# A change to a kernel

A Trainium2 kernel in raw Bass. Each change is traced through the code before it is run; then its result is given, and at the end why.

## The inputs

From the reference program:

~~~python
D_MODEL = 1024
BATCH = 1
SEQ = 512
DEPTH = 1
NSA_HEADS = 16
NSA_KV_GROUPS = 2
NSA_HEADS_PER_GROUP = NSA_HEADS // NSA_KV_GROUPS
NSA_HEAD_DIM = 64
CMP_BLOCK = 32
CMP_STRIDE = 16
CMP_HIDDEN = 256
SLC_BLOCK = 64
SLC_TOPN = 16
WINDOW = 512
Q_BLOCK = 128
ROPE_THETA = 500000.0
ROPE_DIM = NSA_HEAD_DIM // 4
FORCED_SCORE = 1.0e4
RET_HEADS = 8
RET_KEY_DIM = 64
RET_VAL_DIM = 128
RET_CHUNK = 128
RET_ROPE_THETA = 10000.0
D_FF = 2816
EPS = 1e-6
GN_EPS = 1e-5
NEG_INF = -1e30
NSA_Q_W = NSA_HEADS * NSA_HEAD_DIM
NSA_KV_W = NSA_KV_GROUPS * NSA_HEAD_DIM
NSA_GATE_W = 3 * NSA_HEADS
RET_QK_W = RET_HEADS * RET_KEY_DIM
RET_V_W = RET_HEADS * RET_VAL_DIM
IN_WIDTHS = (NSA_Q_W, NSA_KV_W, NSA_KV_W, NSA_KV_W, NSA_KV_W, NSA_KV_W, NSA_KV_W,
             NSA_GATE_W, RET_QK_W, RET_QK_W, RET_V_W, RET_V_W, 2 * D_MODEL)
D_IN = sum(IN_WIDTHS)
CHUNK = 64
SB_HEADS = 8
SB_HEAD_DIM = 64
SB_WIDTH = SB_HEADS * SB_HEAD_DIM
DA_HEADS = 4
DA_HEAD_DIM = 64
N_SUB = 3
NEG = -1e30
def setup_inputs(seed=0):
    out = dict(first_inputs(seed))
    for name, value in second_inputs(seed + 1).items():
        if name != "x":
            out[name + "_2"] = value
    return out
def setup_inputs(seed=0):
    import zlib
    import numpy as np
    out = dict(_drawn_inputs(seed))
    spreads = {}
    factors = {'ffn1_norm': 5.087,
     'mix_norm': 3.817,
     'cmp_pos_emb': 15.469,
     'ret_gn_gain': 22.806,
     'ffn2_norm': 19.424,
     'final_norm': 7.937,
     'b_ada_2': 3.785,
     'da_lambda_q1_2': 64.0,
     'da_lambda_k1_2': 64.0,
     'da_subln_2': 19.064,
     'norm_pre_2': 4.032,
     'norm_post_2': 4.082,
     'da_lambda_q2_2': 8.0,
     'da_lambda_k2_2': 7.623}
    for name, (base, spread) in spreads.items():
        noise = np.random.default_rng([zlib.crc32(name.encode()), seed]).standard_normal(out[name].shape)
        drawn = base * np.exp(spread * noise) if base else spread * noise
        out[name] = __import__('jax').numpy.asarray(drawn.astype(out[name].dtype))
    for name, factor in factors.items():
        out[name] = (out[name] * factor).astype(out[name].dtype)
    return out
~~~

## The kernel

This version passes the check below. Parts that the changes do not touch are left out, as marked.

~~~python
from contextlib import ExitStack, contextmanager
import numpy as np
import concourse.bass as bass
from concourse import mybir
F32 = mybir.dt.float32
F32R = mybir.dt.float32r
BF16 = mybir.dt.bfloat16
ALU = mybir.AluOpType
ACT = mybir.ActivationFunctionType
AX = mybir.AxisListType
P = 128
T = 512
TB = T // P
D = 1024
KD = D // P
FF = 2816
KF = FF // P
EPS = 1e-6
GN_EPS = 1e-5
DH = 64
SCALE = DH ** -0.5
N_CMP = (T - 32) // 16 + 1
UNIT = 1024
RING = 4
LOOKAHEAD = 3
LAMBDA_INIT = 0.8 - 0.6 * 1.0
ADA = 9 * D
ADA_CHUNK = ADA // 8
DOWN_TILES = (8, 8, KF - 16)
VG_W = 2 * P + 48
NEG = -1.0e30
SPANS = {0: (0, T), 1: (T, T - P), 3: (2 * T - P, P), 2: (2 * T, T - 2 * P)}
SPAN_ORDER = (0, 1, 3, 2)
START = 256
class Mark:
    def __init__(self, eng, base, offset, loop):
        self.eng, self.base, self.offset, self.loop = eng, base, offset, loop
class Loop:
    def __init__(self, start, per, names):
        self.start, self.per, self.names, self.i, self.n, self.open = start, per, names, None, 0, True
class Counts:
    def __init__(self, nc, sems, learned):
        self.nc, self.sems, self.count = nc, sems, {e: START for e in sems}
        self.pending, self.seen = {}, {}
        self.learned, self.k, self.loop_now, self.tail = learned, 0, None, None
    def mark(self, eng, instr, name=None):
        instr.then_inc(self.sems[eng], 1)
        self.count[eng] += 1
        lp = self.loop_now
        if lp is None:
            return Mark(eng, self.count[eng], 0, None)
        off = self.count[eng] - lp.start[eng]
        if name:
            lp.names[name] = (eng, off)
        return Mark(eng, lp.start[eng], off, lp)
    def wait(self, on, *marks):
        for m in marks:
            if m is None:
                continue
            if m.loop is None:
                self.need(on, m.eng, None, m.base)
            elif m.loop.open:
                self.need(on, m.eng, m.loop, m.base + m.offset)
            else:
                self.need(on, m.eng, None, m.base + (m.loop.n - 1) * m.loop.per[m.eng] + m.offset)
    def wait_last_turn(self, on, *names):
        lp = self.loop_now or self.tail
        for name in names:
            if lp is None or name not in lp.names:
                continue
            eng, off = lp.names[name]
            if lp.open:
                self.need(on, eng, lp, lp.start[eng] + off - lp.per[eng])
            else:
                self.need(on, eng, None, lp.start[eng] + (lp.n - 1) * lp.per[eng] + off)
    def need(self, on, eng, loop, value):
        mine = (on.engine, eng, loop)
        if self.seen.get(mine, -1) < value:
            self.pending.setdefault(on.engine, {})[mine] = value
            self.seen[mine] = value
    def flush_all(self):
        for on in (self.nc.tensor, self.nc.scalar, self.nc.vector, self.nc.gpsimd, self.nc.sync):
            self.ready(on)
    def ready(self, on):
        for (_, eng, loop), value in self.pending.pop(on.engine, {}).items():
            on.wait_ge(self.sems[eng], value if loop is None else loop.i * loop.per[eng] + value)
        return on
# ... lines 88 to 96 left out
        before = dict(self.seen)
# ... lines 98 to 102 left out
        self.seen = before
# ... lines 104 to 130 left out
class Builder:
# ... lines 132 to 135 left out
    def __init__(self, nc, dram, out, learned, stack):
# ... lines 137 to 139 left out
        sem = lambda name: stack.enter_context(nc.semaphore(name))
# ... lines 141 to 150 left out
    def at(self, name, shape, dtype, offset):
        size = int(np.prod(shape[1:])) * (2 if dtype == BF16 else 4)
        return self.nc.alloc_sbuf_tensor_at(name, list(shape), dtype, offset=offset), offset + size
    def place(self, offset, *specs):
        got = []
        for name, shape, dtype in specs:
            t, offset = self.at(name, shape, dtype, offset)
            offset = (offset + 31) // 32 * 32
            got.append(t)
        assert offset <= self.nc.sbuf_usable_end, (specs[0][0], offset)
        return got, offset
    def pe(self, ins, name=None):
        return self.c.mark("pe", ins, name)
    def act(self, ins, name=None):
        return self.c.mark("act", ins, name)
    def dve(self, ins, name=None):
        return self.c.mark("dve", ins, name)
    def pool(self, ins, name=None):
        return self.c.mark("pool", ins, name)
    def wait(self, on, *marks):
        self.c.wait(on, *marks)
    def barrier(self):
        nc = self.nc
        engs = [("pe", nc.tensor), ("act", nc.scalar), ("dve", nc.vector), ("pool", nc.gpsimd)]
        marks = [self.c.mark(n, e.drain()) for n, e in engs]
        for _, e in engs:
            self.wait(e, *marks)
        self.last_barrier = marks
# ... lines 179 to 195 left out
    def split_unit(self, name, u, i):
# ... lines 197 to 199 left out
        at = (lambda v: v) if i is None else (lambda v: i * per + v)
# ... lines 201 to 203 left out
        self.scalar.activation(self.split[:, s, 0, :], self.raw[:, s, :], ACT.Copy
                             ).then_inc(self.hi_done, 1)
        nc.gpsimd.wait_ge(self.hi_done, at(g + 1))
        self.gpsimd.tensor_tensor(self.split[:, s, 1, :], self.raw[:, s, :],
                                self.split[:, s, 0, :].bitcast(F32), ALU.subtract
                                ).then_inc(self.lo_done, 1)
    def three_passes(self, out, w_at, x_hi, x_lo, slot, first, last, weight_moves=False):
        w_hi, w_lo = self.split[:, slot, 0, w_at], self.split[:, slot, 1, w_at]
        for k, (w, x) in enumerate(((w_hi, x_hi), (w_hi, x_lo), (w_lo, x_hi))):
            lhs, rhs = (x, w) if weight_moves else (w, x)
            mm = self.tensor.matmul(out, lhs, rhs, start=first and k == 0, stop=last and k == 2)
        return mm
    def unit_ready(self, name, u, i):
        g, per = self.plan[name]["unit"] + u, len(self.plan[name]["widths"])
        self.nc.tensor.wait_ge(self.lo_done, RING + g + 1 if i is None else i * per + (RING + g + 1))
        return g % RING
    def unit_result(self, on, name, u, i):
        g, per = self.plan[name]["unit"] + u, len(self.plan[name]["widths"])
        on.wait_ge(self.used, RING + g + 1 if i is None else i * per + (RING + g + 1))
    def phase(self, name, compute, evacuate):
# ... lines 224 to 226 left out
        def turn(i, ahead):
            self.load_units(name, i)
            for u in range(per):
                slot = self.unit_ready(name, u, i)
                compute(u, i, slot).then_inc(self.used, 1)
                if u < ahead:
                    self.split_unit(name, u + LOOKAHEAD, i)
                evacuate(u, i)
# ... lines 235 to 248 left out
        self.c.tail = None
    def load_table(self, tile, src):
        self.scalar.dma_start(tile, src).then_inc(self.table_sem, 16)
        self.tables += 16
    def tables_here(self, *engines):
        for e in engines:
            e.wait_ge(self.table_sem, self.tables)
    def square_into_ssq(self, src, idx, after=()):
# ... lines 257 to 268 left out
    def clear_ssq(self):
        self.ssq_last = self.dve(self.vector.memset(self.ssq[:, :], 0.0))
# ... lines 271 to 296 left out
    def split_pair(self, dst_hi, dst_lo, src, after):
        nc = self.nc
        self.wait(nc.scalar, after)
        h = self.act(self.scalar.activation(dst_hi, src, ACT.Copy))
        self.wait(nc.vector, h)
        return self.dve(self.vector.tensor_tensor(dst_lo, src, dst_hi.bitcast(F32), ALU.subtract))
# ... lines 303 to 316 left out
    def ffn(self, pre, residual):
        nc, c = self.nc, self.c
        def up(u, i, slot):
            if u % 2 == 0:
                c.wait_last_turn(nc.tensor, f"silu{u // 2}")
            else:
                c.wait_last_turn(nc.tensor, f"mul{u // 2}")
            for k in range(KD):
                mm = self.three_passes(self.ps[:, u, :], slice(k * P, (k + 1) * P), self.hs[:, 0, k, :],
                                       self.hs[:, 1, k, :], slot, k == 0, k == KD - 1)
            return mm
# ... lines 328 to 350 left out
        def down(u, i, slot):
            mt, part = u // 3, u % 3
            if part == 0:
                c.wait_last_turn(nc.tensor, f"resid{mt}")
            k0 = sum(DOWN_TILES[:part])
            for k in range(DOWN_TILES[part]):
                mm = self.three_passes(self.ps[:, mt, :], slice(k * P, (k + 1) * P),
                                       self.a_s[:, 0, k0 + k, :], self.a_s[:, 1, k0 + k, :], slot,
                                       k0 + k == 0, k0 + k == KF - 1)
            return mm
        def down_evac(u, i):
            if u % 3 == 2:
                self.unit_result(nc.vector, pre + ".down", u, i)
                residual(u // 3, i, 4)
        self.clear_ssq()
        self.phase(pre + ".down", down, down_evac)
        self.barrier()
    def add_residual(self, scale):
        nc = self.nc
        def residual(mt, i, per_turn):
            k = mt if i is None else i * per_turn + mt
            if i is None:
                k = self.peeled * per_turn + mt
            m = self.dve(self.vector.scalar_tensor_tensor(self.x[:, k, :], self.ps[:, mt, :], scale,
                                                        self.x[:, k, :], ALU.mult, ALU.add), f"resid{mt}")
            self.square_into_ssq(self.x[:, k, :], mt, after=(m,))
        return residual
    def keep_output(self):
        nc = self.nc
        def residual(mt, i, per_turn):
            k = (self.peeled * per_turn + mt) if i is None else i * per_turn + mt
            m = self.dve(self.vector.tensor_copy(self.y[:, k, :], self.ps[:, mt, :]), f"resid{mt}")
            self.square_into_ssq(self.y[:, k, :], mt, after=(m,))
        return residual
# ... lines 385 to 398 left out
    def fm_tile(self, u, slot, bank, src, k_from=0, k_n=KD):
        for k in range(k_n):
            mm = self.three_passes(self.ps[:, bank, :], slice((k_from + k) * P, (k_from + k + 1) * P),
                                   src[0][:, k, :], src[1][:, k, :], slot, k == 0, k == k_n - 1)
        return mm
    def fm_project(self, name, dst, func=ACT.Copy, hook=None):
        nc, c = self.nc, self.c
        def compute(u, i, slot):
            c.wait_last_turn(nc.tensor, f"evac{u}")
            return self.fm_tile(u, slot, u, self.h_parts)
        def evac(u, i):
            t = i * 4 + u
            if u % 2 == 0 or func != ACT.Copy:
                self.unit_result(nc.scalar, name, u, i)
                self.act(self.scalar.activation(dst[:, t, :], self.ps[:, u, :], func), f"evac{u}")
            else:
                self.unit_result(nc.vector, name, u, i)
                self.dve(self.vector.tensor_copy(dst[:, t, :], self.ps[:, u, :]), f"evac{u}")
            if hook:
                hook(u, i)
# ... lines 419 to 422 left out
        def compute(u, i, slot):
            if u == 0 and in_loop:
                c.wait_last_turn(nc.tensor, "tm_act", "tm_dve")
            for kk in range(2):
                k = 2 * u + kk
                for b in range(TB):
                    mm = self.three_passes(self.ps[:, 4 + b, 0:width], slice(kk * width, (kk + 1) * width),
                                           self.hs[:, 0, k, b * P:(b + 1) * P],
                                           self.hs[:, 1, k, b * P:(b + 1) * P], slot,
                                           k == 0, k == KD - 1, weight_moves=True)
            return mm
        def evac(u, i):
            if u == 3:
                self.unit_result(nc.scalar, name, u, i)
                self.unit_result(nc.vector, name, u, i)
                for b in range(TB):
                    for dst, src in parts(b, i, self.ps[:, 4 + b, 0:width]):
                        if b % 2 == 0:
                            self.act(self.scalar.activation(dst, src, ACT.Copy), "tm_act")
                        else:
                            self.dve(self.vector.tensor_copy(dst, src), "tm_dve")
            if hook:
                hook(u, i)
        self.phase(name, compute, evac)
    def ada_chunk(self, chunk, u, i, turn_name):
# ... lines 448 to 474 left out
        if u == 3:
# ... lines 476 to 489 left out
            self.ada_out = self.dve(self.vector.tensor_tensor(self.mod[:, cols], self.ps[:, self.ada_bank, 0:nine],
                                                            self.b_ada[:, cols], ALU.add), "ada_out")
    def rope(self, out, x, perm, cos, sin, bank, scratch, n=T, free=(), after=()):
        nc = self.nc
        self.wait(nc.tensor, *after, *free)
        m = self.pe(self.tensor.matmul(self.ps[:, bank, 0:n], perm, x, start=True, stop=True))
        self.wait(nc.vector, *after, *free)
        a = self.dve(self.vector.tensor_tensor(scratch[:, 0:n], x, cos, ALU.mult))
        self.wait(nc.vector, m, a)
        b = self.dve(self.vector.tensor_tensor(out, self.ps[:, bank, 0:n], sin, ALU.mult))
        self.wait(nc.vector, a, b)
        return self.dve(self.vector.tensor_tensor(out, out, scratch[:, 0:n], ALU.add))
# ... lines 502 to 504 left out
        def keys(s):
            return (s % TB + 1) * P
# ... lines 507 to 542 left out
    def pv(self, s, n, blocks, evacs, taken, v_rows, v_width, take):
        nc, c = self.nc, self.c
        self.wait(nc.tensor, evacs[s])
        if s < 2:
            c.wait_last_turn(nc.tensor, f"take{n - 2 + s}")
        else:
            self.wait(nc.tensor, taken[s - 2])
        out = self.ps[:, 4 + s % 2, 0:v_width]
        for kb in range(blocks):
            mm = self.tensor.matmul(out, self.pt[:, s % 2, kb * P:(kb + 1) * P], v_rows(s, kb),
                                  start=kb == 0, stop=kb == blocks - 1)
        m = self.pe(mm, f"pv{s}")
        self.pv_mark[s % 2] = m
        self.wait(nc.vector, m)
        taken[s] = take(s, out)
    def softmax(self, s, src, keys, free, free_name, scale, name):
        nc, c = self.nc, self.c
        mx, nb = self.small[:, s:s + 1], self.small[:, 16 + s:17 + s]
        m = self.dve(self.vector.tensor_reduce(mx, src, AX.X, ALU.max))
        self.wait(nc.vector, m)
        m = self.dve(self.vector.tensor_scalar(nb, mx, -scale, None, ALU.mult))
        self.wait(nc.scalar, m, free)
        if free_name:
            c.wait_last_turn(nc.scalar, free_name)
            c.wait_last_turn(nc.scalar, f"take{s}")
        return self.act(self.scalar.activation(self.pb[:, s % 2, 0:keys], src, ACT.Exp, bias=nb, scale=scale,
                                             accum_out=self.sums[:, s:s + 1]), name)
    def turn_back(self, src, bank, after):
        nc = self.nc
        self.wait(nc.tensor, *after)
        for b in range(TB):
            mm = self.tensor.transpose(self.ps[:, bank, b * P:(b + 1) * P], src[:, b, :], self.ident[:, :])
        return self.pe(mm, "turned_back")
    def retention(self):
        nc, c = self.nc, self.c
        cos, sin, perm = self.rope_r
# ... lines 579 to 663 left out
    def gate_retention(self, ret_hi, ret_lo, att_hi, att_lo):
        nc, c = self.nc, self.c
        def compute(u, i, slot):
            c.wait_last_turn(nc.tensor, f"silu{u}")
            return self.fm_tile(u, slot, u, self.h_parts)
        def evac(u, i):
# ... lines 670 to 677 left out
            self.wait(nc.vector, m)
            self.dve(self.vector.tensor_tensor(ret_lo[:, t, :], g, ret_hi[:, t, :].bitcast(F32), ALU.subtract),
                     f"lo{u}")
            h = self.act(self.scalar.activation(att_hi[:, t, :], self.pq[:, t, :], ACT.Copy))
            self.wait(nc.vector, h)
            self.dve(self.vector.tensor_tensor(att_lo[:, t, :], self.pq[:, t, :], att_hi[:, t, :].bitcast(F32),
                                               ALU.subtract))
        self.phase("a.in.gr", compute, evac)
    def compress_inputs(self):
        nc = self.nc
        marks = []
        for kv in range(2):
            for g in range(2):
                rows = slice(64 * g, 64 * g + 64)
                tok = self.pq[rows, 8 + kv, :]
                for par in range(2):
                    src = self.shifted(tok, par)
                    out = self.cx[64 * par:64 * par + 64, kv, :, g * N_CMP:(g + 1) * N_CMP]
                    pos = self.pos[rows, par, :].unsqueeze(2).to_broadcast([64, 16, N_CMP])
                    marks.append(self.dve(self.vector.tensor_tensor(out, src, pos, ALU.add)))
        self.wait(nc.scalar, *marks[-1:])
        self.wait(nc.vector, *marks[-1:])
        h = self.act(self.scalar.activation(self.cxs[:, 0, :, :, :].rearrange("p a b c -> p (a b c)"),
                                          self.cx[:, :, :, :].rearrange("p a b c -> p (a b c)"), ACT.Copy))
        self.wait(nc.vector, h)
        m = self.dve(self.vector.tensor_tensor(self.cxs[:, 1, :, :, :].rearrange("p a b c -> p (a b c)"),
                                             self.cx[:, :, :, :].rearrange("p a b c -> p (a b c)"),
                                             self.cxs[:, 0, :, :, :].rearrange("p a b c -> p (a b c)").bitcast(F32),
                                             ALU.subtract))
        self.wait(nc.tensor, m)
    def shifted(self, tok, par):
        ap = tok[:, par:par + 1]
        return bass.AP(ap.tensor, ap.offset, [ap.ap[0], [2, 16], [16, N_CMP]])
    def compress(self):
        nc = self.nc
        def compute(u, i, slot):
            kv, part = u // 4, u % 4
            for jj in range(4):
                j = part * 4 + jj
                for hf in range(2):
                    mm = self.three_passes(self.ps[:, 2 * kv + hf, 0:2 * N_CMP],
                                           slice(jj * 256 + hf * P, jj * 256 + (hf + 1) * P),
                                           self.cxs[:, 0, kv, j, :], self.cxs[:, 1, kv, j, :], slot,
                                           j == 0, j == 15)
            return mm
        def evac(u, i):
            if u == 7:
                self.unit_result(nc.scalar, "a.cmp", u, i)
                for kv in range(2):
                    for hf in range(2):
                        m = self.act(self.scalar.activation(self.hid[:, kv, hf, :], self.ps[:, 2 * kv + hf, 0:2 * N_CMP],
                                                          ACT.Gelu_apprx_tanh))
                self.wait(nc.tensor, m)
                for g in range(2):
                    for hf in range(2):
                        mm = self.tensor.matmul(self.ps[64 * g:64 * g + 64, 4, 0:N_CMP], self.w2[:, 0, hf, :],
                                              self.hid[:, 0, hf, g * N_CMP:(g + 1) * N_CMP],
                                              start=hf == 0, stop=hf == 1)
                    for hf in range(2):
                        mm = self.tensor.matmul(self.ps[0:N_CMP, 5 + g, 0:64],
                                              self.hid[:, 1, hf, g * N_CMP:(g + 1) * N_CMP], self.w2[:, 1, hf, :],
                                              start=hf == 0, stop=hf == 1)
                m = self.pe(mm)
                z = self.dve(self.vector.memset(self.vc[:, :, :], 0.0))
                self.wait(nc.vector, m, z)
                kcopy = self.dve(self.vector.tensor_copy(self.kc_raw[:, :], self.ps[:, 4, 0:N_CMP]))
                for g in range(2):
                    for h in range(2):
                        row = 64 * h + 32 * g
                        v = self.dve(self.vector.tensor_copy(self.vc[row:row + N_CMP, h, 64 * g:64 * g + 64],
                                                             self.ps[0:N_CMP, 5 + g, 0:64]))
                cos, sin, perm = self.rope_n
                self.rope(self.kc[:, :], self.kc_raw[:, :], perm[:, :], self.cmp_cos[:, 0:N_CMP],
                          self.cmp_sin[:, 0:N_CMP], 7, self.scratch, n=N_CMP, after=(kcopy, v))
        self.phase("a.cmp", compute, evac)
    def named(self, name, mark):
        self.recent[name] = mark
        if self.c.loop_now is not None:
            self.c.loop_now.names[name] = (mark.eng, mark.offset)
        return mark
    def after(self, on, *names):
        for name in names:
            if name in self.recent:
                self.wait(on, self.recent[name])
            else:
                self.c.wait_last_turn(on, name)
    def span(self, first, block):
        off, n = SPANS[block]
        return self.ps[:, first + off // T, off % T:off % T + n]
    def split_q(self, src, z, ready):
        nc = self.nc
        self.wait(nc.scalar, ready)
        self.after(nc.scalar, f"q{z}_used")
        hi = [self.act(self.scalar.activation(self.q_parts[64 * r:64 * r + 64, z, r, :], src[64 * r:64 * r + 64, :],
                                              ACT.Copy, scale=SCALE)) for r in range(2)]
        self.wait(nc.vector, *hi)
        for r in range(2):
            own, other = slice(64 * r, 64 * r + 64), slice(64 - 64 * r, 128 - 64 * r)
            m = self.dve(self.vector.scalar_tensor_tensor(
                self.q_parts[other, z, r, :], src[own, :], SCALE,
                self.q_parts[own, z, r, :].bitcast(F32), ALU.mult, ALU.subtract))
        return self.named(f"q{z}_ready", m)
    def split_k(self, src, hi, lo, ready):
        nc = self.nc
        self.wait(nc.scalar, ready)
        for r in range(2):
            own, other = slice(64 * r, 64 * r + 64), slice(64 - 64 * r, 128 - 64 * r)
            m = self.act(self.scalar.activation(hi[own, r, :], src[own, :], ACT.Copy))
            self.act(self.scalar.activation(hi[other, r, :], src[own, :], ACT.Copy))
            self.wait(nc.vector, m)
            last = self.dve(self.vector.tensor_tensor(lo[own, :], src[own, :], hi[own, r, :].bitcast(F32),
                                                      ALU.subtract))
        return last
    def max_scores(self, head, z, r, k_hi, k_lo, bias):
        nc = self.nc
        own = slice(64 * r, 64 * r + 64)
        self.after(nc.tensor, f"q{z}_ready", "max_read")
        for a in SPAN_ORDER:
            b = TB - 1 - a
            n, out = (b + 1) * P, self.span(0, a)
            q = slice(b * P, (b + 1) * P)
            self.tensor.matmul(out, self.q_parts[:, z, r, q], k_hi[:, 0:n], start=True, stop=False)
            self.tensor.matmul(out, self.q_parts[own, z, r, q], k_lo[own, 0:n], start=False, stop=False)
            m = self.named("q_scored", self.pe(bias(out, False, n)))
            if a == SPAN_ORDER[0]:
                self.after(nc.vector, "max_split")
            if a == 1:
                continue
            self.wait(nc.vector, m)
            for done in ((1, 3) if a == 3 else (a,)):
                col = head * TB + TB - 1 - done
                self.named("max_read", self.dve(self.vector.tensor_reduce(
                    self.small[:, col:col + 1], self.span(0, done), AX.X, ALU.max)))
    def max_parts(self, heads):
        nc = self.nc
        n = heads * TB
        self.after(nc.vector, "max_read", "max_turned")
        m = self.dve(self.vector.tensor_scalar(self.max_hl[:, 0, 0:n], self.small[:, 0:n], -1.0, None, ALU.mult))
        self.wait(nc.vector, m)
        return self.named("max_split", self.dve(self.vector.scalar_tensor_tensor(
            self.max_hl[:, 1, 0:n], self.small[:, 0:n], -1.0, self.max_hl[:, 0, 0:n].bitcast(F32), ALU.mult,
            ALU.subtract)))
    def max_rows(self, heads, psum):
        nc = self.nc
        rows = 2 * heads * TB
        self.after(nc.tensor, "max_split", "max_rows_made", "bank7_read")
        m = self.named("max_turned", self.pe(self.tensor.matmul(
            psum[0:rows, :], self.max_hl[:, :, 0:heads * TB], self.ident_r[:, :], start=True, stop=True)))
        self.wait(nc.vector, m)
        self.after(nc.vector, "k_scored")
        return self.named("bank7_read", self.named("max_rows_made", self.dve(self.vector.tensor_tensor(
            self.max_row[0:rows, :].rearrange("p (b n) -> p b n", b=TB),
            psum[0:rows, :].unsqueeze(1).to_broadcast([rows, TB, P]),
            self.block_rows[0:rows, :].rearrange("p (b n) -> p b n", b=TB), ALU.mult))))
    def prob_scores(self, head, heads, z, r, k_hi, k_lo, bias):
        nc = self.nc
        own = slice(64 * r, 64 * r + 64)
        rows = 2 * heads * TB
        self.after(nc.tensor, f"q{z}_ready", "prob_read", "max_rows_made")
        self.after(nc.scalar, f"pv{head % 2}")
        for a in SPAN_ORDER:
            out, q, k = self.span(3, a), slice(a * P, T), slice(a * P, (a + 1) * P)
            self.tensor.matmul(out, k_hi[:, k], self.q_parts[:, z, r, q], start=True, stop=False)
            self.tensor.matmul(out, k_lo[own, k], self.q_parts[own, z, r, q], start=False, stop=False)
            self.tensor.matmul(out, self.head_rows[0:rows, head, :], self.max_row[0:rows, q], start=False, stop=False)
            m = self.named("k_scored", self.pe(bias(out, True, T - a * P)))
            self.named(f"q{z}_used", m)
            if a == 1:
# ... lines 846 to 852 left out
    def times_v(self, head, v_rows, out_of):
        nc = self.nc
        self.after(nc.tensor, f"prob{head % 2}", "pv_read")
        for qb in range(TB):
            for kb in range(qb + 1):
                off = SPANS[kb][0] + (qb - kb) * P
                mm = self.tensor.matmul(out_of(qb), self.prob[:, head % 2, off:off + P], v_rows(kb),
                                        start=kb == 0, stop=kb == qb)
        return self.named(f"pv{head % 2}", self.pe(mm))
    def nsa(self):
        nc, c = self.nc, self.c
        cos, sin, perm = self.rope_n
        self.recent = {}
        m = self.act(self.scalar.activation(self.ident_r[:, :], self.ident[:, :], ACT.Copy))
        self.act(self.scalar.activation(self.head_rows[:, :, :], self.head_rows_raw[:, :].rearrange("p (h n) -> p h n", n=P),
                                        ACT.Copy))
        for kind in range(2):
            k = self.pq[:, 10 + kind, :]
            m = self.rope(k, k, perm[:, :], cos[:, :], sin[:, :], 7, self.scratch)
            m = self.split_k(k, self.k_hi[:, 2 * kind:2 * kind + 2, :], self.k_lo[:, kind, :], m)
            self.wait(nc.tensor, m)
            self.wait(nc.vector, m)
        z = self.dve(self.vector.memset(self.kc_wide[:, :], 0.0))
        self.dve(self.vector.memset(self.pc[:, :, :], 0.0))
        self.wait(nc.vector, z)
        for g in range(2):
            own = slice(64 * g, 64 * g + 64)
            self.dve(self.vector.tensor_copy(self.kc_wide[own, 32 * g:32 * g + N_CMP], self.kc[own, :]))
        self.barrier()
        heads = [(g, kind) for g in range(2) for kind in range(2)]
        def causal(out, transposed, n):
            if transposed:
                return self.tensor.matmul(out[:, 0:P], self.causal_bf[:, :], self.ident_bf[:, :], start=False, stop=True)
            return self.tensor.matmul(out[:, n - P:n], self.ident_bf[:, :], self.causal_bf[:, :], start=False, stop=True)
        def k_of(h):
            g, kind = heads[h]
            return self.k_hi[:, 2 * kind + g, :], self.k_lo[:, kind, :]
        def make_q(tile, z):
            self.after(nc.tensor, "bank7_read")
            self.after(nc.vector, f"q{z}_split", "q_rope_read")
            m = self.rope(self.q_rope[:, :], self.pq[:, tile, :], perm[:, :], cos[:, :], sin[:, :], 7, self.scratch)
            self.named("bank7_read", m)
            self.named(f"q{1 - z}_split", self.split_q(self.q_rope, z, m))
        def cmp_scores(tile, z):
            pc = self.pc[:, :, 0:N_CMP]
            small = lambda k: self.small[:, 16 + 8 * k:24 + 8 * k]
            self.after(nc.vector, f"taken{z}")
            gate = self.dve(self.vector.tensor_copy(self.gate_slot[:, z, :, :], self.gates[:, :, bass.ds(tile * 6, 6)]))
            self.after(nc.tensor, "bank7_read")
            for b in range(TB):
                mm = self.tensor.matmul(self.ps[:, 7, b * P:(b + 1) * P], self.q_rope[:, b * P:(b + 1) * P],
                                        self.kc_wide[:, :], start=True, stop=True)
            m = self.named("q_rope_read", self.pe(mm))
            self.wait(nc.vector, m)
            self.after(nc.vector, "cmp_turned")
            for g in range(2):
                m = self.named("bank7_read", self.dve(self.vector.scalar_tensor_tensor(
                    self.pc[:, g::2, 0:N_CMP],
                    self.ps[:, 7, :].rearrange("p (a n) -> p a n", n=P)[:, :, 32 * g:32 * g + N_CMP], SCALE,
                    self.cmp_bias[:, g::2, 0:N_CMP], ALU.mult, ALU.add)))
            self.wait(nc.vector, m)
            m = self.dve(self.vector.tensor_reduce(small(0), pc, AX.X, ALU.max))
            wide = lambda k: small(k).unsqueeze(2).to_broadcast([P, 8, N_CMP])
            self.wait(nc.vector, m)
            m = self.dve(self.vector.tensor_tensor(pc, pc, wide(0), ALU.subtract))
            self.wait(nc.scalar, m)
            m = self.act(self.scalar.activation(pc, pc, ACT.Exp))
            return m, gate
        def cmp_gated(z, m, gate):
            pc = self.pc[:, :, 0:N_CMP]
            small = lambda k: self.small[:, 16 + 8 * k:24 + 8 * k]
            wide = lambda k: small(k).unsqueeze(2).to_broadcast([P, 8, N_CMP])
            self.wait(nc.vector, m)
            m = self.dve(self.vector.tensor_tensor(pc, pc, self.cmp_mask[:, :, 0:N_CMP], ALU.mult))
            self.wait(nc.vector, m)
            m = self.dve(self.vector.tensor_reduce(small(1), pc, AX.X, ALU.add))
            self.wait(nc.vector, m)
            m = self.dve(self.vector.tensor_scalar(small(2), small(1), 1e-20, None, ALU.max))
            self.wait(nc.vector, m)
            m = self.dve(self.vector.reciprocal(small(3), small(2)))
            self.wait(nc.vector, m, gate)
            m = self.dve(self.vector.tensor_tensor(small(2).rearrange("p (b g) -> p b g", g=2),
                                                   small(3).rearrange("p (b g) -> p b g", g=2),
                                                   self.gate_slot[:, z, :, 0:6:3], ALU.mult))
            self.wait(nc.vector, m)
            return self.named("cmp_gated", self.dve(self.vector.tensor_tensor(pc, pc, wide(2), ALU.mult)))
        def cmp_turn():
            self.after(nc.tensor, "cmp_gated", "bank7_read")
            for h in range(2):
                mm = self.tensor.transpose(self.ps[:, 7, h * P:(h + 1) * P], self.pc[:, 4 * h:4 * h + 4, :]
                                           .rearrange("p a n -> p (a n)"), self.ident[:, :])
            t = self.named("cmp_turned", self.pe(mm))
            self.wait(nc.scalar, t)
            self.after(nc.scalar, "cmp_done")
            self.named("bank7_read", self.act(self.scalar.activation(self.pct[:, :], self.ps[:, 7, 0:2 * P], ACT.Copy)))
        def cmp_out(z):
            self.after(nc.tensor, "bank7_read")
            for b in range(TB):
                mm = self.tensor.matmul(self.ps[:, 7, b * P:(b + 1) * P], self.pct[:, b // 2 * P:(b // 2 + 1) * P],
                                        self.vc[:, b % 2, :], start=True, stop=True)
            t = self.named("cmp_done", self.pe(mm))
            self.wait(nc.scalar, t)
            self.after(nc.scalar, f"out{z}_turned")
            self.named(f"out{z}_started", self.named("bank7_read", self.act(self.scalar.activation(
                self.o_slot[:, z, :, :].rearrange("p b n -> p (b n)"), self.ps[:, 7, :], ACT.Copy))))
        pv_out = self.ps[:, 6, :].rearrange("p (b n) -> p b n", b=TB)
        def take(h, z):
# ... lines 960 to 970 left out
            o = self.o_slot[:, z, :, 64 * g:64 * g + 64]
            self.named(f"taken{z}", self.dve(self.vector.tensor_tensor(o, o, self.weighed[:, :, :], ALU.add)))
            self.wait(nc.vector, self.recent[f"taken{z}"])
        def v_of(h):
            g, kind = heads[h]
            at = (2 * kind + g) * (DH + 1)
            return lambda kb: self.vg[:, kb, :, :].rearrange("p h d -> p (h d)")[:, at:at + P]
        def pv(h, z):
            self.times_v(h, v_of(h), lambda qb: pv_out[:, qb, :])
            take(h, z)
        mx = self.ps[:, 7, 0:P]
        make_q(0, 0)
        for h in range(4):
            self.max_scores(h, 0, heads[h][0], *k_of(h), causal)
        m, gate = cmp_scores(0, 0)
        cmp_gated(0, m, gate)
        cmp_turn()
        cmp_out(0)
        self.max_parts(4)
        self.max_rows(4, mx)
        make_q(1, 1)
        self.barrier()
        self.recent = {}
        with c.loop(4) as i:
            for z in range(2):
                tile, nz = i * 2 + z, 1 - z
                for h in range(4):
                    self.prob_scores(h, 4, z, heads[h][0], *k_of(h), causal)
                    self.max_scores(h, nz, heads[h][0], *k_of(h), causal)
                    if h == 0:
                        m, gate = cmp_scores(i * 2 + (z + 1), nz)
                    if h == 3:
                        self.max_parts(4)
                    if h > 0:
                        pv(h - 1, z)
                    if h == 1:
                        cmp_gated(nz, m, gate)
                    if h == 2:
                        cmp_turn()
                    if h == 3:
                        cmp_out(nz)
                        self.max_rows(4, mx)
                pv(3, z)
                make_q(i * 2 + (z + 2), z)
                self.after(nc.tensor, "pv_read", "max_rows_made", f"taken{z}")
                for b in range(TB):
                    mm = self.tensor.transpose(self.ps[:, 6, b * P:(b + 1) * P], self.o_slot[:, z, b, :], self.ident[:, :])
                m = self.named(f"out{z}_turned", self.pe(mm))
                self.wait(nc.scalar, m)
                self.named("pv_read", self.act(self.scalar.activation(self.pq[:, tile, :], self.ps[:, 6, :], ACT.Copy)))
        self.recent = {}
    def stick_breaking(self):
        nc, c = self.nc, self.c
        nc.scalar.preload_act_table_set("natural_log_exp_and_others")
        with c.loop(4) as i:
            c.wait_last_turn(nc.scalar, "scored7")
            q = self.act(self.scalar.activation(self.q_slot[:, :], self.p2[:, i, :], ACT.Copy))
            k = self.act(self.scalar.activation(self.k_slot[:, :], self.p2[:, i + 4, :], ACT.Copy))
            self.wait(nc.tensor, q, k)
            work = self.sb_work
            def score(s, bank, n):
                r, b = s // 4, s % 4
                rows = slice(64 * r, 64 * r + 64)
                self.tensor.matmul(self.ps[:, bank, 0:n], self.q_slot[rows, b * P:(b + 1) * P],
                                 self.k_slot[rows, 0:n], start=True, stop=False)
                return self.tensor.matmul(self.ps[:, bank, n - P:n], self.ident_bf[:, :], self.strict_bf[:, :],
                                        start=False, stop=True)
            chain = {}
            def prob(s, bank, n, scored, free, free_name):
                sl = s % 2
                if s == 7:
                    c.loop_now.names["scored7"] = ("pe", scored.offset)
                zs, l, rs, w = (work[:, j, sl, 0:n] for j in range(4))
                ls_rs = work[:, 2, sl, 1:n + 1]
                self.wait(nc.scalar, scored)
                if s < 2:
                    c.wait_last_turn(nc.scalar, f"prob{6 + s}")
                z = self.act(self.scalar.activation(zs, self.ps[:, bank, 0:n], ACT.Copy, scale=SCALE), f"zs{s}")
                a = self.act(self.scalar.activation(l, self.ps[:, bank, 0:n], ACT.Abs, scale=SCALE))
                self.wait(nc.scalar, a)
                a = self.act(self.scalar.activation(l, l, ACT.Exp, scale=-1.0))
                self.wait(nc.scalar, a)
                a = self.act(self.scalar.activation(l, l, ACT.Ln, bias=1.0))
                self.wait(nc.vector, z, a)
                if s < 2:
                    c.wait_last_turn(nc.vector, f"prob{6 + s}")
                m = self.dve(self.vector.scalar_tensor_tensor(l, zs, 0.0, l, ALU.min, ALU.subtract))
                self.wait(nc.vector, m)
                m = self.dve(self.vector.tensor_tensor(w, l, zs, ALU.subtract))
                self.wait(nc.vector, m)
                m0 = self.dve(self.vector.memset(work[:, 2, sl, n:n + 1], 0.0))
# ... lines 1062 to 1069 left out
            def v_rows(s, kb):
                return self.v2[:, kb, bass.ds(i * P + 64 * (s // 4), 64)]
            def take(s, out):
                if s == 0:
                    c.wait_last_turn(nc.vector, "turned_back")
                return self.dve(self.vector.tensor_copy(self.o_slot[:, s % 4, 64 * (s // 4):64 * (s // 4) + 64], out),
                                f"take{s}")
# ... lines 1077 to 1080 left out
            self.wait(nc.vector, back)
            h = self.act(self.scalar.activation(self.sb_s[:, 0, i, :], self.ps[:, 7, :], ACT.Copy))
            self.wait(nc.vector, h)
            self.dve(self.vector.tensor_tensor(self.sb_s[:, 1, i, :], self.ps[:, 7, :],
                                             self.sb_s[:, 0, i, :].bitcast(F32), ALU.subtract), "split_lo")
    def differential(self):
        nc, c = self.nc, self.c
        with c.loop(4) as i:
            c.wait_last_turn(nc.scalar, "biased")
            self.scalar.dma_start(self.bias_slot[:, :], self.dram["alibi"][i]).then_inc(self.decay_sem, 16)
            c.wait_last_turn(nc.scalar, "scored7")
            q = self.act(self.scalar.activation(self.q_slot[:, :], self.p2[:, i + 8, :], ACT.Copy))
            k = self.act(self.scalar.activation(self.k_slot[:, :], self.p2[:, i + 12, :], ACT.Copy))
            self.wait(nc.tensor, q, k)
            nc.vector.wait_ge(self.decay_sem, i * 16 + (64 + 16))
            def score(s, bank, n):
                r, b = s // 4, s % 4
                rows = slice(64 * r, 64 * r + 64)
                return self.tensor.matmul(self.ps[:, bank, 0:n], self.q_slot[rows, b * P:(b + 1) * P],
                                        self.k_slot[rows, 0:n], start=True, stop=True)
            def prob(s, bank, n, scored, free, free_name):
                if s == 7:
                    c.loop_now.names["scored7"] = ("pe", scored.offset)
                self.wait(nc.vector, scored)
                if s < 2:
                    c.wait_last_turn(nc.vector, f"prob{6 + s}")
                st = self.da_s[:, s % 2, 0:n]
                m = self.dve(self.vector.scalar_tensor_tensor(st, self.ps[:, bank, 0:n], SCALE,
                                                            self.bias_slot[:, T - n:T], ALU.mult, ALU.add), "biased")
                self.wait(nc.vector, m)
                return self.softmax(s, st, n, free, free_name, 1.0, f"prob{s}")
            def v_rows(s, kb):
                return self.v2[:, kb, bass.ds(i * P + 512, P)]
# ... lines 1114 to 1205 left out
    def project_out(self, name, residual):
        nc, c = self.nc, self.c
        def compute(u, i, slot):
            c.wait_last_turn(nc.tensor, f"resid{u}")
            return self.fm_tile(u, slot, u, self.h_parts)
        def evac(u, i):
            self.unit_result(nc.vector, name, u, i)
            residual(u, i, 4)
        self.clear_ssq()
        self.phase(name, compute, evac)
        self.barrier()
    def build(self):
# ... lines 1218 to 1237 left out
        self.ps = self.stack.enter_context(nc.psum_tensor("ps", [P, 8, T], F32))
        self.decay_sem = self.stack.enter_context(nc.semaphore("decay_landed"))
# ... lines 1240 to 1246 left out
        for dst, src in loads:
            nc.sync.dma_start(dst, src).then_inc(self.const_sem, 16)
        for k, (dst, src) in enumerate(masks):
# ... lines 1250 to 1286 left out
        self.pq, self.pr = pqr[:, 0:12, :], pqr[:, 12:20, :]
# ... lines 1288 to 1303 left out
        (cos, sin, perm, self.decay, self.sd), _ = place(
            after_vr, ("cos_r", [P, T], F32), ("sin_r", [P, T], F32), ("perm_r", [P, P], F32),
            ("decay", [P, 2, T], F32), ("decayed", [P, TB, T], F32))
        self.q_slot, self.k_slot, self.scratch = (self.tmp[:, j, :] for j in range(3))
# ... lines 1308 to 1335 left out
        (self.prob, self.scratch, self.q_rope), end = place(
            squares, ("prob", [P, 2, 5 * T // 2], F32), ("rope_scratch", [P, T], F32), ("q_rope", [P, T], F32))
# ... lines 1338 to 1427 left out
def program(nc, dram, out, learned):
    with ExitStack() as stack:
        b = Builder(nc, dram, out, learned, stack)
        b.build()
# ... lines 1432 to 1434 left out
    def rope_table(rot, theta, pos):
        half, d = rot // 2, p % DH
        freqs = f(theta) ** (-(np.arange(half, dtype=f) * f(2.0) / f(rot)))
        ang = pos.astype(f)[None, :] * freqs[d % half][:, None]
        inside = (d < rot)[:, None]
        cos = np.where(inside, np.cos(ang), f(1)).astype(f)
        sin = np.where(inside, np.where((d < half)[:, None], -np.sin(ang), np.sin(ang)), f(0)).astype(f)
        src = np.where(d < half, p + half, np.where(d < rot, p - half, p))
        perm = np.zeros((P, P), f)
        perm[src, p] = 1
        return cos, sin, perm
# ... lines 1446 to 1473 left out
def tiles(w):
    k, m = w.shape
    return w.reshape(k // P, P, m // P, P).transpose(2, 1, 0, 3)
# ... lines 1477 to 1480 left out
    add = lambda x: parts.append(np.ascontiguousarray(x).reshape(-1))
    def ffn(gate, up, down):
        g, u = tiles(gate), tiles(up)
        add(np.stack([g, u], axis=1))
        for m in tiles(down):
            k = 0
            for n in DOWN_TILES:
                add(m[:, k:k + n, :])
                k += n
    def token_major(w):
        add(w.reshape(4, 2, P, w.shape[1]).transpose(0, 2, 1, 3))
# ... lines 1492 to 1516 left out
    both = np.concatenate([tiles(a["w_branch_sb_2"][0]), tiles(a["w_branch_da_2"][0])], axis=2)
    add(np.stack([tiles(ga2), tiles(gd2), both], axis=1))
# ... lines 1519 to 1534 left out
def kernel(**inputs):
# ... lines 1536 to 1541 left out
    for _ in range(2):
        nc = bacc.Bacc("TRN2", target_bir_lowering=False, num_devices=1)
        dram = {n[3:]: nc.dram_tensor(n, v.shape, mybir.dt.from_np(v.dtype), kind="ExternalInput").ap()
                for n, v in arrays.items()}
        out = nc.dram_tensor("out_t", (D, T), F32, kind="ExternalOutput").ap()
# ... lines 1547 to 1550 left out
~~~

## The check

Each version is built for the chip and then run in the instruction-level simulator with its race detector on. The run must end, and the outputs must be finite and agree with the reference within bounds. A version can fail by a data race, a semaphore race, a deadlock, NaN or inf, wrong values, a read of memory that it has not written, or a refusal by the build. The simulator fills memory that was never written with NaN and refuses most reads of bytes that still belong to an earlier tile.

## Change 1, to the kernel above

~~~diff
--- before.py
+++ after.py
@@ -769,13 +769,12 @@
         self.wait(nc.scalar, ready)
         self.after(nc.scalar, f"q{z}_used")
         hi = [self.act(self.scalar.activation(self.q_parts[64 * r:64 * r + 64, z, r, :], src[64 * r:64 * r + 64, :],
-                                              ACT.Copy, scale=SCALE)) for r in range(2)]
+                                              ACT.Copy)) for r in range(2)]
         self.wait(nc.vector, *hi)
         for r in range(2):
             own, other = slice(64 * r, 64 * r + 64), slice(64 - 64 * r, 128 - 64 * r)
-            m = self.dve(self.vector.scalar_tensor_tensor(
-                self.q_parts[other, z, r, :], src[own, :], SCALE,
-                self.q_parts[own, z, r, :].bitcast(F32), ALU.mult, ALU.subtract))
+            m = self.dve(self.vector.tensor_tensor(
+                self.q_parts[other, z, r, :], src[own, :], self.q_parts[own, z, r, :].bitcast(F32), ALU.subtract))
         return self.named(f"q{z}_ready", m)
     def split_k(self, src, hi, lo, ready):
         nc = self.nc
@@ -888,17 +887,25 @@
             g, kind = heads[h]
             return self.k_hi[:, 2 * kind + g, :], self.k_lo[:, kind, :]
         def make_q(tile, z):
+            q, out = self.pq[:, tile, :], self.q_rope[:, :]
+            self.after(nc.gpsimd, "q_rope_ready")
+            a = self.pool(self.gpsimd.tensor_tensor(self.scratch[:, :], q, cos[:, :], ALU.mult))
             self.after(nc.tensor, "bank7_read")
-            self.after(nc.vector, f"q{z}_split", "q_rope_read")
-            m = self.rope(self.q_rope[:, :], self.pq[:, tile, :], perm[:, :], cos[:, :], sin[:, :], 7, self.scratch)
-            self.named("bank7_read", m)
-            self.named(f"q{1 - z}_split", self.split_q(self.q_rope, z, m))
+            m = self.pe(self.tensor.matmul(self.ps[:, 7, :], perm[:, :], q, start=True, stop=True))
+            self.wait(nc.vector, m)
+            self.after(nc.vector, "q_split", "q_rope_read")
+            m = self.named("bank7_read", self.dve(self.vector.scalar_tensor_tensor(
+                out, self.ps[:, 7, :], SCALE, sin[:, :], ALU.mult, ALU.mult)))
+            self.wait(nc.vector, a, m)
+            m = self.named("q_rope_ready", self.dve(self.vector.scalar_tensor_tensor(
+                out, self.scratch[:, :], SCALE, out, ALU.mult, ALU.add)))
+            self.named("q_split", self.split_q(self.q_rope, z, m))
         def cmp_scores(tile, z):
             pc = self.pc[:, :, 0:N_CMP]
             small = lambda k: self.small[:, 16 + 8 * k:24 + 8 * k]
             self.after(nc.vector, f"taken{z}")
             gate = self.dve(self.vector.tensor_copy(self.gate_slot[:, z, :, :], self.gates[:, :, bass.ds(tile * 6, 6)]))
-            self.after(nc.tensor, "bank7_read")
+            self.after(nc.tensor, "bank7_read", "q_rope_ready")
             for b in range(TB):
                 mm = self.tensor.matmul(self.ps[:, 7, b * P:(b + 1) * P], self.q_rope[:, b * P:(b + 1) * P],
                                         self.kc_wide[:, :], start=True, stop=True)
@@ -906,10 +913,10 @@
             self.wait(nc.vector, m)
             self.after(nc.vector, "cmp_turned")
             for g in range(2):
-                m = self.named("bank7_read", self.dve(self.vector.scalar_tensor_tensor(
+                m = self.named("bank7_read", self.dve(self.vector.tensor_tensor(
                     self.pc[:, g::2, 0:N_CMP],
-                    self.ps[:, 7, :].rearrange("p (a n) -> p a n", n=P)[:, :, 32 * g:32 * g + N_CMP], SCALE,
-                    self.cmp_bias[:, g::2, 0:N_CMP], ALU.mult, ALU.add)))
+                    self.ps[:, 7, :].rearrange("p (a n) -> p a n", n=P)[:, :, 32 * g:32 * g + N_CMP],
+                    self.cmp_bias[:, g::2, 0:N_CMP], ALU.add)))
             self.wait(nc.vector, m)
             m = self.dve(self.vector.tensor_reduce(small(0), pc, AX.X, ALU.max))
             wide = lambda k: small(k).unsqueeze(2).to_broadcast([P, 8, N_CMP])
@@ -1001,17 +1008,17 @@
                         m, gate = cmp_scores(i * 2 + (z + 1), nz)
                     if h == 3:
                         self.max_parts(4)
+                        make_q(i * 2 + (z + 2), z)
                     if h > 0:
                         pv(h - 1, z)
                     if h == 1:
                         cmp_gated(nz, m, gate)
+                        cmp_turn()
                     if h == 2:
-                        cmp_turn()
+                        cmp_out(nz)
                     if h == 3:
-                        cmp_out(nz)
                         self.max_rows(4, mx)
                 pv(3, z)
-                make_q(i * 2 + (z + 2), z)
                 self.after(nc.tensor, "pv_read", "max_rows_made", f"taken{z}")
                 for b in range(TB):
                     mm = self.tensor.transpose(self.ps[:, 6, b * P:(b + 1) * P], self.o_slot[:, z, b, :], self.ident[:, :])
~~~

### Trace

1. The hunks in order.
 - `split_q`: the scale leaves both the ACT copy and the DVE residual. It touches `q_parts` and the `q_rope` source.
 - `make_q`: the `rope` call is replaced by a Pool product into `scratch`, a PE matmul into bank 7 and two DVE instructions into `q_rope`. New names are `q_rope_ready` and `q_split`; `q{z}_split` goes.
 - `cmp_scores`: PE also waits for `q_rope_ready`, and the bank 7 evacuation loses its SCALE.
 - Loop body: `make_q` moves from after `pv(3, z)` to h=3 before `pv(2)`, `cmp_turn` from h=2 to h=1, and `cmp_out` from h=3 to h=2.

2. Is the scale applied once? The first DVE write makes `out = (ps * SCALE) * sin`; the second makes `scratch * SCALE + out`, with scratch = q·cos. So `q_rope` is SCALE·rope(q). Its readers are `split_q` (no scale now) and the `cmp_scores` matmul (no scale in its evacuation now). SCALE is 64^-0.5 = 0.125, a power of two, so rounding is unaffected. `kc_wide` and the k parts were never scaled. The values agree.

3. Are the operands legal? The Pool instruction reads `pq` and `cos` and writes `scratch`, all SBUF; the Trainium skill's PSUM page bars GpSimd from PSUM, and none is named here. The first DVE instruction has one PSUM input (bank 7) and `sin` in SBUF. The second has two SBUF inputs, both starting at partition 0. In `split_q`, `src[own]` and `q_parts[own]` start together at 0 or 64, which is the same-quadrant condition of the Trainium skill's vector page; only the output goes to the other half. The new `tensor_tensor` in `cmp_scores` has one PSUM input. All are allowed.

4. `scratch`: can Pool overwrite it before DVE has read it? Pool waits by `self.after(nc.gpsimd, "q_rope_ready")`, the mark of the DVE instruction that reads `scratch`. In `make_q(0, 0)` `recent` is without the name, but `self.barrier()` just before makes Pool wait on DVE, whose k ropes used the scratch. In `make_q(1, 1)` the name is in `recent`. In the loop, z=0 of trip 0 finds `recent` without the name and takes `wait_last_turn`: start + off − per, at most start, already met, with the preloop barrier ordering the real access. At z=1 the recent mark serves. In trip 1, z=0, the formula gives trip 0's last `q_rope_ready`, from z=1. In the reverse direction, `self.wait(nc.vector, a, m)` holds DVE for the Pool write.

5. Pool's read of `pq[tile]` against the ACT write `self.pq[:, tile, :]`: tile t is read in half-trip t−2 and overwritten at the end of half-trip t. ACT's `split_q` waits `ready` = `q_rope_ready`, whose DVE instruction waited for `a` and for the PE mark. Hence ACT has passed both reads before any such write. The final calls read tiles 8 and 9, the `8 + kv` tiles that `compress_inputs` reads; the loop writes only 0 to 7.

6. `q_rope`: the first DVE instruction overwrites it after `q_split` and `q_rope_read`. `q_split` is the last DVE residual, issued after `self.wait(nc.vector, *hi)`, so the ACT reads are covered. `q_rope_read` is the PE mark of `cmp_scores`, set at h=0 of the same half-trip. Does the one name `q_split` lose what two did? There is one `q_rope`, and the latest call is always the one to wait for. The readers: `split_q`'s ACT waits `ready`, its DVE follows through `hi`, and PE in `cmp_scores` has the added `q_rope_ready`. In `make_q`, `bank7_read` is now only the first of the two writes.

7. Right tile? In half-trip t, `cmp_scores` takes t+1 and `q_rope` holds what half-trip t−1 made, (t−1)+2 = t+1. At trip 0, z=0 it holds tile 1 from `make_q(1, 1)`. The same-trip `make_q` comes at h=3, after h=0. Correct.

8. `q_parts[z]` is now rewritten while heads are still being finished. Is it still being read? Its last reader is `prob_scores(3, 4, z, ...)`, issued just before; each span sets `q{z}_used`, so the recent mark is the last span's. ACT waits for it, and DVE's residual waits for ACT. `max_scores(3, nz)` reads the other slot. `pv(2)` and `pv(3)` read `prob` and v. Next half-trip `max_scores` waits for `q{z}_ready`, the last DVE residual, which covers both engines' writes.

9. Bank 7, in order of the new body: h0 `cmp_scores` (PE, DVE read), h1 `cmp_turn` (PE, ACT read), h2 `cmp_out` (PE, ACT read), h3 `make_q` (PE, DVE read), h3 `max_rows` (PE, DVE read). Each PE write follows `bank7_read`, which names exactly the reader before it. `cmp_out` also needs `pct`: its `bank7_read` is the ACT copy that wrote `pct`, and nothing renames it between h1 and h2. So no two engines meet in the bank.

10. Other effects of the earlier `cmp_turn` and `cmp_out`. `cmp_turn` waits `cmp_gated`, issued directly before; `pct` is rewritten after `cmp_done`. `cmp_out` writes `o_slot[nz]` after `out{nz}_turned`, the transposes that ended half-trip t−1. `gate_slot[nz]` is rewritten after `taken{nz}`, as printed. `take` and the end of `prob_scores` are partly left out; their unseen waits are not guessed at.

11. Is there a cycle? At h1, PE in `cmp_turn` waits for DVE's gating, which waits for ACT's Exp from h0 and PE's `pv(0)`; both are issued earlier. At h3, PE's rotation waits for ACT's h2 copy; DVE waits for that PE mark and for Pool; Pool waits only for an older DVE mark; ACT waits for DVE and for PE's h3 scores; DVE's residuals wait for ACT. `max_rows` follows on PE and DVE. Every wait points to an instruction earlier in program order, so no cycle forms.

12. Does Pool counting work inside this loop? `Counts` keeps a count per semaphore, Pool included through `barrier`, and `split_unit` already waits on Pool with `i`. The `loop` body is left out; the printed lines show no exclusion of Pool.

13. Weighing: no fault was found. The riskiest new access is the Pool write of `scratch`, closed by `self.after(nc.gpsimd, "q_rope_ready")` on one side and `self.wait(nc.vector, a, m)` on the other. The residual risk is the unseen `loop` and `take`. The forecast is that the version passes.

Verdict before the run: it passes the check (chance of passing: 88 in 100).

### Result

The version passed the check.

## Why change 1 passed

A near version failed with a data race:

~~~text
RaceCondition: Serialization hazard (Pool instruction with Q7 core 0 reading SBUF partitions 64-79 then Pool instruction with Q7 core 4 reading SBUF partitions 64-79): the earlier instruction is Pool instruction #119 and engine Pool is only synchronized with Pool instructions through #117 when the current instruction issues; two Q7 cores both reading, or both writing, the same 16 SBUF partitions at the same time can corrupt data and hang the Pool engine (seen on trn2 hardware). Make the Pool engine wait for the earlier instruction's completion before it issues the current one.
Earlier instruction:
[cut]
~~~

From that version to this one:

~~~diff
--- before.py
+++ after.py
@@ -771,8 +771,8 @@
         hi = [self.act(self.scalar.activation(self.q_parts[64 * r:64 * r + 64, z, r, :], src[64 * r:64 * r + 64, :],
                                               ACT.Copy)) for r in range(2)]
-        self.wait(nc.gpsimd, *hi)
+        self.wait(nc.vector, *hi)
         for r in range(2):
             own, other = slice(64 * r, 64 * r + 64), slice(64 - 64 * r, 128 - 64 * r)
-            m = self.pool(self.gpsimd.tensor_tensor(
+            m = self.dve(self.vector.tensor_tensor(
                 self.q_parts[other, z, r, :], src[own, :], self.q_parts[own, z, r, :].bitcast(F32), ALU.subtract))
         return self.named(f"q{z}_ready", m)
~~~

The easiest place to break was the engine that computes the residual in `split_q`. Its two trips slice `src[own, :]` at partition 0 and at partition 64.

The near version issued that subtraction on Pool. Q7 cores are counted from an operand's start partition, so in trip r=1 core 0 reads partitions 64-79. A full-height Pool instruction starting at 0, such as `self.gpsimd.tensor_tensor(self.scratch[:, :], q, cos[:, :], ALU.mult)`, reads partitions 64-79 with core 4.

The message names those cores. The pair is likely #119, the r=1 residual of `make_q(0, 0)`, and the product of `make_q(1, 1)`. That product waits only for `q_rope_ready`, a DVE mark that follows the earlier product, likely #117. This fits "only synchronized with Pool instructions through #117".

Here `m = self.dve(self.vector.tensor_tensor(` keeps the shifted slices off Pool, and `self.wait(nc.vector, *hi)` moves with it. The printed Pool compute that remains, this product and the subtraction in `split_unit`, takes all partitions from 0, so each core keeps its own 16.

The rule about two reading cores comes from the message. The Trainium skill's GPSIMD page adds that consecutive Pool instructions are no barrier between cores. The simulator pass does not settle chip behaviour.

The trace in hindsight. Steps 4, 6, 8 and 9 carried the forecast, closing `scratch`, `q_rope`, `q_parts` and bank 7 with printed waits.

What the trace left open is the Q7 core map: step 3 tested the Pool operands only for PSUM, and step 4 ordered Pool against DVE but not against other Pool instructions. That was the near version's fault, and it is absent here because the shifted residual is on DVE.

Steps 10 and 12 touched left-out lines, in `take`, `prob_scores` and `loop`. The pass settles those doubts for the simulator.

To carry over. When elementwise work moves to Pool, compare the start partitions of its operands with those of neighbouring Pool instructions: if they differ, two Q7 cores may meet on the same 16 partitions, and Pool must wait for the earlier instruction's own completion.
